# A change to a kernel

A Trainium2 kernel in raw Bass. Each change is traced through the code before it is run; then its result is given, and at the end why.

## The inputs

From the reference program:

~~~python
D_MODEL = 2048
BATCH = 1
SEQ = 256
DEPTH = 1
HEAD_DIM = 128
GRID_W = 64
Q_BLOCK = 128
EPS = 1e-6
A_HEADS = D_MODEL // (2 * HEAD_DIM)
A_KV_HEADS = A_HEADS // 4
A_GROUP = A_HEADS // A_KV_HEADS
A_ROPE_THETA = 10000.0
AXIAL_DIM = HEAD_DIM // 2
B_VDIM = 2 * HEAD_DIM
B_HEADS = D_MODEL // (2 * B_VDIM)
PARTIAL_ROPE_DIM = HEAD_DIM // 4
PARTIAL_ROPE_THETA = 500000.0
A_Q = A_HEADS * HEAD_DIM
A_KV = A_KV_HEADS * HEAD_DIM
B_QK = B_HEADS * 2 * HEAD_DIM
B_V = B_HEADS * B_VDIM
D_IN = A_Q + 2 * A_KV + 2 * B_QK + B_V
D_MIX = A_Q + B_V
D_FF = 5632
DEPTH_2 = 2
CTX_LEN = 256
POOL_WIDTH = D_MODEL // 4
CONV_WIDTH = D_MODEL // 4
NA_WIDTH = D_MODEL - POOL_WIDTH - CONV_WIDTH
MIX_WIDTH = POOL_WIDTH + NA_WIDTH + CONV_WIDTH
POOL_WINDOWS = (2, 4, 8, 16)
POOL_GROUP = POOL_WIDTH // len(POOL_WINDOWS)
NA_HEAD_DIM = 64
NA_HEADS = NA_WIDTH // NA_HEAD_DIM
NA_KH = 8
NA_KW = 16
ROPE_THETA = 10000.0
CONV_K = 31
NORM_EPS = 1e-6
LN_EPS = 1e-5
OFF_A_V = 0
def setup_inputs(seed=0):
    out = dict(first_inputs(seed))
    for name, value in second_inputs(seed + 1).items():
        if name != "x":
            out[name + "_2"] = value
    return out
def setup_inputs(seed=0):
    import zlib
    import numpy as np
    out = dict(_drawn_inputs(seed))
    spreads = {}
    factors = {'ffn1_norm': 5.081,
     'mix_norm': 3.025,
     'a_q_norm': 8.0,
     'a_k_norm': 8.0,
     'b_q_norm': 4.934,
     'b_k_norm': 4.578,
     'b_subln': 5.887,
     'ffn2_norm': 8.0,
     'out_norm': 2.875,
     'ctx_2': 2.794,
     'b_mod_2': 8.0,
     'norm_g_2': 8.0,
     'pool_scale_2': 4.243,
     'na_rpb_2': 24.703,
     'conv_dw_b_2': 57.762,
     'conv_ln_g_2': 42.021,
     'conv_ln_b_2': 64.0,
     'conv_pw_b_2': 60.247,
     'final_norm_g_2': 21.201}
    for name, (base, spread) in spreads.items():
        noise = np.random.default_rng([zlib.crc32(name.encode()), seed]).standard_normal(out[name].shape)
        drawn = base * np.exp(spread * noise) if base else spread * noise
        out[name] = __import__('jax').numpy.asarray(drawn.astype(out[name].dtype))
    for name, factor in factors.items():
        out[name] = (out[name] * factor).astype(out[name].dtype)
    return out
~~~

## The kernel

This version passes the check below. Parts that the changes do not touch are left out, as marked.

~~~python
from contextlib import ExitStack
import numpy as np
import concourse.bass as bass
from concourse import mybir
F32 = mybir.dt.float32
F32R = mybir.dt.float32r
ACT = mybir.ActivationFunctionType
ALU = mybir.AluOpType
AX = mybir.AxisListType.X
P = 128
D = 2048
KT = D // P
# ... lines 13 to 19 left out
A_HEADS, B_HEADS = 8, 4
# ... lines 21 to 67 left out
def build(nc, a, out, xs_dram):
    ctx = ExitStack()
    with ctx:
        sem_names = """raw0 raw1 raw2 raw3 hi_made lo_made pieces_used acc_done acc_taken tp_done tg_full tg_hi
            tg_lo ss_made var_made sd_made const_in rows_in cols_made cols_taken gate_act dve_step
             x_in0 x_in1 x_in2 x_in3 sq_made oh_hi oh_lo rope_in roped qk_ss qk_sd cg_done cg_taken s_done m_ready p_made pn_made
            o_done o_taken lam_e ob_made x4_in xs_out ctx_in c_raw c_again modg0 modg1 modd0 modd1 mod_done silu_c
# ... lines 75 to 78 left out
        S = {n: ctx.enter_context(nc.semaphore(n)) for n in sem_names}
# ... lines 80 to 103 left out
        vd = at("vd", Q + 12 * K1, [P, 2, B_HEADS * L])
        qkT = at("qkT", Q + 36 * K1, [P, 26, L])
        ob = at("ob", Q + 62 * K1, [P, B_HEADS, 2, L])
# ... lines 107 to 172 left out
        obs = keep("obs", [P, 2 * B_HEADS])
# ... lines 174 to 210 left out
        phase("at1", 0, 0, B_HEADS)
# ... lines 212 to 319 left out
        def chunk_pieces(pe, src, nt, p0, kts, bank, free, after=None, before=None, apart=False, between=None):
# ... lines 321 to 404 left out
        def o_total(n):
            return B_HEADS + 8 * (3 if n > 0 else 0) + 8 * (2 if n > 1 else 0)
# ... lines 407 to 418 left out
        def _(sp):
# ... lines 420 to 459 left out
            for ly in range(2):
# ... lines 461 to 489 left out
                sp.wait_ge(S["o_taken"], o_total(ly + 1))
# ... lines 491 to 498 left out
        def _(act):
# ... lines 500 to 768 left out
                    if j in (12, 13):
                        t = j - 12
                        act.wait_ge(S["acc_taken"], phases["ca1"].taken)
                        square(sqj2[:, t], x4[:, 2 + t, 3 * CH:D], ssp[:, 2 + t, 3:4])
                    if j == 15:
                        z_root(2, 4)
                if 16 * c + j == 28:
                    z_take(zst2, 1, 1, 3)
                for n in ctx_kts(16 * c + j):
                    z_hi(phases["n41"], n, (1,))
            units = 0
            cgs = 12
            for ly in range(2):
                nt = NT[ly]
                z_side = (ca0_side, ca1_side)[ly]
                def ca_side(c, j, ly=ly, nt=nt, z_side=z_side):
                    z_side(c, j)
                    ph = phases[f"ca{ly}"]
                    if c in (2, 4) and 5 <= j < 5 + nt:
                        act.wait_ge(S["acc_taken"], ph.taken + c * nt)
                        t = j - 5
                        if c == 2:
                            act.activation(ca[:, 1, t], ca[:, 1, t], ACT.Sigmoid).then_inc(S["sig_made"], 1)
                        else:
                            act.activation(ca[:, 4, t], ca[:, 4, t], ACT.Silu).then_inc(S["ag_made"], 1)
                    if c == 3 and j in (2, 3, 8, 9):
                        k = (2, 3, 8, 9).index(j)
                        if k == 0:
                            act.wait_ge(S["pad_made"], 2 * (ly + 1))
                        act.wait_ge(S["yt_done"], 4 * ly + k + 1)
                        act.activation(yT[:, k, 0:nt // 2, PAD:PAD + L],
                                       tp[k % 2][:, 0:nt * P].rearrange("p (s n) -> p s n", n=L),
                                       ACT.Copy).then_inc(S["yt_taken"], 1)
                    if (c, j) in pool_places(ly)[1]:
                        g = pool_places(ly)[1].index((c, j))
                        act.wait_ge(S["pl_done"], 4 * ly + g + 1)
                        act.activation(pdT[:, g, 0:nt * P], cg[g % 2][:, 0:nt * P], ACT.Copy).then_inc(S["pl_taken"], 1)
                for n in range(LOOK):
                    z_side(0, n)
                stream(phases[f"ca{ly}"].pieces, 5, after=ca_side)
                def gate_c(c, j, ly=ly, nt=nt):
                    if c == 0 and 5 <= j < 5 + nt:
                        act.wait_ge(S["acc_taken"], phases[f"ca{ly}"].taken + 5 * nt)
                        act.activation(gC[:, j - 5], ca[:, 2, j - 5], ACT.Silu).then_inc(S["gc_made"], 1)
                for k, (nm_, _, n_, _) in enumerate(SEGS[ly]):
                    stream(phases[f"s{ly}{nm_}"].pieces, n_, after=gate_c if k == 0 else None)
                U = 6 if nt == 4 else 4
                u0, v0, kinds = units, units // 2, kinds_of(nt)
                act.wait_ge(S["acc_taken"], phases[f"mx{ly}"].taken)
                act.activation(qkvg[:, 3, 0:nt], qkvg[:, 3, 0:nt], ACT.Silu).then_inc(S["gates_made"], 1)
                act.wait_ge(S["z_made"], (5 if ly else 0) + 1)
                act.activation(sv[:, 0:nt], sv[:, 0:nt], ACT.Sqrt).then_inc(S["cf_sd"], 1)
                for t in range(nt):
                    k = (4 if ly else 0) + t
                    act.wait_ge(S["cz_done"], k + 1)
                    if t >= 2:
                        act.wait_ge(S["pw_done"], k - 1)
                    for c in range(4):
                        ins = act.activation(sT[:, t % 2, c * P:(c + 1) * P], cg[t % 2][:, c * P:(c + 1) * P], ACT.Silu,
                                             scale=cvec[:, 8 + 4 * ly + c:9 + 4 * ly + c],
                                             bias=cvec[:, 16 + 4 * ly + c:17 + 4 * ly + c])
                    ins.then_inc(S["s_made"], 1)
                def take_k(p):
                    act.wait_ge(S["cg_done"], cgs + 2 * p + 2)
                    act.activation(Tk[p % 2][:], cg[1][:], ACT.Copy).then_inc(S["cg_taken"], 1)
                def na_exp(u):
                    s = u % 4
                    act.wait_ge(S["m_ready"], 16 + u0 + u + 1)
                    if kinds[u % U][1] < 2:
                        act.activation(pr[:, s], pr[:, s], ACT.Exp, bias=nm4[:, s, 0:1], scale=-1.0,
                                       accum_out=sm4[:, s, 0:1]).then_inc(S["p_made"], 1)
                    else:
                        for t in range(2):
                            cols = slice(t * L, (t + 1) * L)
                            ins = act.activation(pr[:, s, cols], pr[:, s, cols], ACT.Exp, bias=nm4[:, s, t:t + 1], scale=-1.0,
                                                 accum_out=sm4[:, s, t:t + 1])
                        ins.then_inc(S["p_made"], 1)
                def na_pt(u):
                    act.wait_ge(S["pt_done"], u0 + u + 1)
                    act.wait_ge(S["o_done"], 12 + v0 + max(u // 2 - 1, 0))
# ... lines 849 to 862 stand in the diff
                    na_exp(u)
                na_pt(0)
                na_pt(1)
                if G == 2:
                    take_k(1)
                na_groups(step, nt)
                units += 8 * U
                cgs += 16
                def o_hi(n, ly=ly, nt=nt):
                    ph, dst = phases[f"mx{ly}"], hT[0][:, kt_of(n), 0:nt * P]
                    if n in O_TURNED:
                        k = O_TURNED.index(n)
                        act.wait_ge(S["tp_done"], ph.turns + k + 1)
                        act.activation(dst, o_bank(nt, k), ACT.Copy).then_inc(S["tg_hi"], 1)
                    else:
                        act.wait_ge(S["o_taken"], o_total(ly + 1))
                        act.activation(tok_tiles(dst), head_rows(nt, n), ACT.Copy).then_inc(S["tg_hi"], 1)
                def o2_side(c, j, ly=ly, nt=nt):
                    if c == 0 and j < 16:
                        o_hi(j)
                    for i in gate_at(nt, c, j - 6):
                        who, k = strip_of(nt, i)
                        act.wait_ge(S["gs_done"], 8 * ly + i + 1)
                        act.activation(gatb[:, who, k * CH:(k + 1) * CH], cg[i % 2][:], ACT.Copy).then_inc(S["gs_taken"], 1)
                    if c == 0:
                        return
                    for t in range(nt):
                        if j == 5 + 2 * (t // 2) + t % 2:
                            act.wait_ge(S["acc_taken"], phases[f"o2{ly}"].taken + nt * (c - 1) + t + 1)
                            square(sqj2[:, t % 2], x4[:, t, (c - 1) * CH:c * CH], ssp[:, t, c - 1:c])
                    if ly == 0 and j == 10:
                        z_take(zst2, 1, 0, c - 1)
                    if ly == 0 and j == 12:
                        z_take(zst2, 1, 1, c - 1)
                    if c == 3 and j == 14:
                        act.activation(zs[:, 5:6], ones[:, 0:1], ACT.Sqrt)
                    if ly == 0 and c == 3 and j == 15:
                        last_sums(ly, nt)
                        z_take(zst2, 1, 0, 3)
                def last_sums(ly, nt):
                    for t in range(2):
                        act.wait_ge(S["acc_taken"], phases[f"o2{ly}"].taken + 3 * nt + t + 1)
                        square(sqj2[:, t], x4[:, t, 3 * CH:D], ssp[:, t, 3:4])
                    z_root(0, 2)
                for n in range(LOOK):
                    o_hi(n)
                stream(phases[f"o2{ly}"].pieces, 4, last=ly == 1, after=o2_side)
                if ly:
                    last_sums(ly, nt)
            act.wait_ge(S["rs_made"], norms[0])
            act.wait_ge(S["w_made"], x_w[0] + 8)
            act.activation(x4[:, 0], x4[:, 0], ACT.Copy, scale=zs[:, 0:1]).then_inc(S["y_made"], 1)
            act.wait_ge(S["y_made"], 1)
            act.dma_start(out_v[:, 0], x4[:, 0]).then_inc(S["y_out"], 16)
            act.wait_ge(S["y_out"], 32)
        @block.vector
        def _(dve):
            link = Link(dve, S["dve_step"])
            norms = [0, 0]
            sums = [0]
            def group_lo(g, dst, dst_hi, src):
                dve.wait_ge(S["tg_hi"], g + 1)
                dve.tensor_tensor(dst, src, dst_hi, ALU.subtract).then_inc(S["tg_lo"], 1)
            def sum_squares(nt):
                sums[0] += 8
                dve.wait_ge(S["sq_made"], sums[0])
                link(dve.tensor_reduce(ss[:, 0:nt], ssp[:, 0:nt], AX, ALU.add))
                norms[0] += 1
                dve.tensor_scalar(rs[:, 0:nt], ss[:, 0:nt], 1.0 / D, EPS, ALU.mult, ALU.add).then_inc(S["var_made"], 1)
            def reciprocal_root(nt):
                dve.wait_ge(S["sd_made"], norms[0])
                dve.reciprocal(rs[:, 0:nt], sd[:, 0:nt]).then_inc(S["rs_made"], 1)
            def x_lo(ph, v, c):
                for f in range(2):
                    dve.wait_ge(S["tg_hi"], ph.groups + 2 * c + f + 1)
                    for k in range(2):
                        kt = 4 * c + 2 * f + k
                        ins = dve.scalar_tensor_tensor(out=h1[1][:, kt, :], in0=tp[f][:, k * L:(k + 1) * L],
                                                       scalar=vec[:, v * KT + kt:v * KT + kt + 1],
                                                       in1=h1[0][:, kt, :].bitcast(F32), op0=ALU.mult, op1=ALU.subtract)
# ... lines 943 to 1178 left out
            def diff_out(h):
                dve.wait_ge(S["o_done"], 9 + h)
                dve.tensor_copy(ob[:, h], tp[1][:].rearrange("p (t n) -> p t n", n=L)).then_inc(S["o_taken"], 1)
            def diff_squares(h):
                dve.wait_ge(S["o_taken"], h + 1)
# ... lines 1184 to 1375 left out
            for ly in range(2):
# ... lines 1377 to 1446 left out
                U = 6 if nt == 4 else 4
                u0, v0, kinds = units, units // 2, kinds_of(nt)
                dve.wait_ge(S["acc_taken"], phases[f"mx{ly}"].taken)
                cg0 = 12 + 16 * ly
                G = U // 2
# ... lines 1452 to 1475 left out
                def na_gate(g):
                    s, t = 2 * g % 4, kinds[2 * g % U][1]
                    n = 2 if t == 2 else 1
                    dve.wait_ge(S["p_made"], 16 + u0 + 2 * g + 2)
                    wait(dve, "gr_made", v0 + g - 1)
                    link(dve.reciprocal(rr4[:, s:s + 2, 0:n], sm4[:, s:s + 2, 0:n]))
                    for k in range(n):
                        gv = qkvg[:, 3, t + k, g // G * P:(g // G + 1) * P].rearrange("p (e d) -> p e d", d=NA_D)
                        ins = dve.tensor_tensor(gv, gv, rr4[:, s:s + 2, k:k + 1].broadcast_to([P, 2, NA_D]), ALU.mult)
                    ins.then_inc(S["gr_made"], 1)
                def na_out(g):
# ... lines 1487 to 1489 left out
                    block = qkvg[:, 3, t:t + n, g // G * P:(g // G + 1) * P]
                    dve.wait_ge(S["gt_done"], v0 + g + 1)
                    dve.tensor_copy(block, tok_tiles(acc[3][:, cols])).then_inc(S["gt_taken"], 1)
                    dve.wait_ge(S["o_done"], 12 + v0 + g + 1)
                    dve.wait_ge(S["gt_taken"], v0 + g + 1)
                    dve.tensor_tensor(block, tok_tiles(acc[2][:, cols]), block, ALU.mult).then_inc(S["o_taken"], 1)
                def step(g):
                    p = g // G
                    na_gate(g - 1)
                    if g % G == (G - 2) and p < 7:
                        take_q(p + 1)
                    for u in (2 * g + 2, 2 * g + 3):
                        if g + 1 < 8 * G:
# ... lines 1503 to 1534 left out
                if G == 2:
# ... lines 1536 to 1610 left out
        def _(pe):
# ... lines 1612 to 1798 left out
            def diff_values(h):
                pe.wait_ge(S["cg_taken"], 9 + h)
                pe.wait_ge(S["acc_taken"], phases["i1"].taken + (16 if h < 2 else 18))
                if h:
                    pe.wait_ge(S["o_taken"], h)
# ... lines 1804 to 1920 left out
            for ly in range(2):
# ... lines 1922 to 1955 left out
                            ins = pe.matmul(cg[t % 2][:, g * P:(g + 1) * P], pdT[:, g, t * P:(t + 1) * P], wpool[:, g, :],
                                            start=True, stop=True)
                        ins.then_inc(S["py_done"], 1)
                z_stream(phases[f"ca{ly}"], phases[f"n4{ly}"], nt, ca_side)
                pe.wait_ge(S["tg_lo"], phases[f"ca{ly}"].groups)
                before = nt
                for nm_, _, n_, snt in SEGS[ly]:
                    if snt == 2:
                        pair_stream(phases[f"s{ly}{nm_}"], hT_tile, n_, int(nm_ == "q"))
                    else:
                        stream(phases[f"s{ly}{nm_}"], hT_tile, n_, snt, before=before)
                    before = snt
                pe.wait_ge(S["py_taken"], 4 * ly + nt)
                fill(cg[0], 4)
                pe.wait_ge(S["conv_step"], 132 * (ly + 1))
                pe.wait_ge(S["yt_taken"], 4 * (ly + 1))
                for t in range(nt):
                    pe.wait_ge(S["acc_taken"], phases[f"mx{ly}"].taken - 4 + t + 1)
                    for c in range(4):
                        ins = pe.transpose(acc[t][:, c * P:(c + 1) * P], cv[:, c, t * P:(t + 1) * P], ident[:])
                    ins.then_inc(S["cf_done"], 1)
                def normed_turn(t):
                    pe.wait_ge(S["z_made"], (5 if ly else 0) + t + 2)
                    if t >= 2:
                        pe.wait_ge(S["s_made"], (4 if ly else 0) + t - 1)
                    for c in range(4):
                        ins = pe.transpose(cg[t % 2][:, c * P:(c + 1) * P], zb[:, t % 2, c * P:(c + 1) * P], ident[:])
                    ins.then_inc(S["cz_done"], 1)
                def pointwise(t):
                    k = (4 if ly else 0) + t
                    pe.wait_ge(S["s_made"], k + 1)
                    if t >= 2:
                        pe.wait_ge(S["yc_made"], k - 1)
                    for c in range(4):
                        ins = pe.matmul(tp[t % 2][:], sT[:, t % 2, c * P:(c + 1) * P], cpw[:, c, :], start=(c == 0),
                                        stop=(c == 3))
                    ins.then_inc(S["pw_done"], 1)
                U = 6 if nt == 4 else 4
                u0, v0, kinds = units, units // 2, kinds_of(nt)
                G = U // 2
                def staged(p):
                    pe.wait_ge(S["st_dve"], 8 * ly + p + 1)
                    pe.wait_ge(S["cg_taken"], cgs + 2 * p)
                    for m in range(2):
                        for k in range(nt if m == 0 else 4):
                            ins = pe.transpose(cg[m][:, k * P:(k + 1) * P], qkvg[:, m, k, p * P:(p + 1) * P], ident[:])
                        ins.then_inc(S["cg_done"], 1)
                def na_scores(g):
                    pair, t = g // G, kinds[2 * g % U][1]
                    if g % G == 0:
                        pe.wait_ge(S["cg_taken"], cgs + 2 * pair + 2)
                    pe.wait_ge(S["m_ready"], 16 + u0 + 2 * g)
                    q, kk = Tq[pair % 2], Tk[pair % 2]
                    for tt in range(1 if t < 2 else 2):
                        for e in range(2):
                            r = slice(e * NA_D, (e + 1) * NA_D)
                            if t < 2:
                                ins = pe.matmul(acc[e][:], q[r, t * P:(t + 1) * P], kk[r, :], start=True, stop=True)
                            else:
                                ins = pe.matmul(acc[e][:, tt * L:(tt + 1) * L], q[r, L + tt * P:L + (tt + 1) * P],
                                                kk[r, L:2 * L], start=True, stop=True)
                            if t < 2 or tt:
                                ins.then_inc(S["s_done"], 1)
                def na_turn(u):
                    pe.wait_ge(S["p_made"], 16 + u0 + u + 1)
                    pe.wait_ge(S["pt_taken"], max(u0 + u - 1, 0))
                    for j in range(4):
                        src = pr[:, u % 4, j * P:(j + 1) * P] if kinds[u % U][1] < 2 else \
                            pr[:, u % 4, (j % 2) * L + j // 2 * P:(j % 2) * L + j // 2 * P + P]
                        ins = pe.transpose(tp[u % 2][:, j * P:(j + 1) * P], src, ident[:])
                    ins.then_inc(S["pt_done"], 1)
                def na_gate(g):
                    t, c0 = kinds[2 * g % U][1], g % 2 * L
                    pe.wait_ge(S["gr_made"], v0 + g + 1)
                    pe.wait_ge(S["o_taken"], B_HEADS + v0 + max(g - 1, 0))
                    for k in range(2 if t == 2 else 1):
                        ins = pe.transpose(acc[3][:, c0 + k * P:c0 + (k + 1) * P],
                                           qkvg[:, 3, t + k, g // G * P:(g // G + 1) * P], ident[:])
                    ins.then_inc(S["gt_done"], 1)
                def na_values(g):
                    t, c0 = kinds[2 * g % U][1], g % 2 * L
                    w, first, n = (P, 0, 4) if t < 2 else (L, 2, 2)
                    pe.wait_ge(S["pt_taken"], u0 + 2 * g + 2)
                    for j in range(n):
                        for e in range(2):
                            ins = pe.matmul(acc[2][e * NA_D:(e + 1) * NA_D, c0:c0 + w],
                                            qkvg[:, 2, first + j, pair_cols(0, g // G, e * NA_D, NA_D)],
                                            pt[:, (2 * g + e) % 4, j * w:(j + 1) * w], start=(j == 0), stop=(j == n - 1))
                    ins.then_inc(S["o_done"], 1)
                def step(g):
                    p = g // G
                    if g % G == (G - 2) and p < 7:
# ... lines 2048 to 2058 stand in the diff
                    if t + 1 < nt:
                        normed_turn(t + 1)
                    if t == 0:
                        pe.wait_ge(S["cf_in"], 32 * (ly + 1))
                    if t == nt - 1:
                        pe.wait_ge(S["s_made"], (4 if ly else 0) + nt)
                        staged(0)
                    pointwise(t)
                na_scores(0)
                na_scores(1)
                pe.wait_ge(S["yc_made"], (4 if ly else 0) + nt)
                na_turn(0)
                na_turn(1)
                if G == 2:
                    staged(1)
                na_groups(step, nt)
                units += 8 * U
                cgs += 16
                pe.wait_ge(S["pt_taken"], units)
                ring = 8 // nt
                def o_turn(n, ly=ly, nt=nt, ring=ring):
                    ph, kt, k = phases[f"mx{ly}"], kt_of(n), O_TURNED.index(n)
                    if k >= ring:
                        pe.wait_ge(S["tg_lo"], ph.groups + O_TURNED[k - ring] + 1)
                    if k in (2, 3):
                        pe.wait_ge(S["o_taken"], o_total(ly + 1))
                    for t in range(nt):
                        src = ya[:, t, kt * P:(kt + 1) * P] if kt < 4 else gC[:, t, (kt - 12) * P:(kt - 11) * P]
                        ins = pe.transpose(o_bank(nt, k)[:, t * P:(t + 1) * P], src, ident[:])
                    ins.then_inc(S["tp_done"], 1)
                for n in range(ring):
                    o_turn(n)
                def o2_side(c, j, ly=ly, nt=nt, ring=ring, o_turn=o_turn):
                    if c == 0 and j + ring in O_TURNED:
                        o_turn(j + ring)
                    for i in gate_at(nt, c, j - 1):
                        pe.wait_ge(S["gate_diag"], 8 * ly + i + 1)
                        wait(pe, "gs_taken", 8 * ly + i - 1)
                        pe.matmul(cg[i % 2][:], ones[:], dg[:, i % 2], start=True, stop=True).then_inc(S["gs_done"], 1)
                    if ly == 0 and c and j in (8, 10):
                        t0 = j - 8
                        pe.wait_ge(S["acc_taken"], phases["o20"].taken + 4 * (c - 1) + t0 + 2)
                        z_turn(x4, t0, (c - 1) * CH)
                ph = phases[f"o2{ly}"]
                for c in range(4):
                    def free(t, c=c, ph=ph, nt=nt, ly=ly):
                        if c == 0:
                            pe.wait_ge(S["o_taken"], o_total(ly + 1))
                        elif nt == 4:
                            pe.wait_ge(S["acc_taken"], ph.taken + nt * (c - 1) + t + 1)
                        elif c > 1:
                            pe.wait_ge(S["acc_taken"], ph.taken + nt * (c - 2) + t + 1)
                    def x_ready(t):
                        if t == 2:
                            pe.wait_ge(S["acc_taken"], phases["ca1"].taken - 2)
                            z_turn(x4, 0, 3 * CH)
                    b = first_bank(nt, c)
                    chunk_pieces(pe, hT_tile, nt, ph.pieces + 16 * c, 16, acc[b:b + nt], free, lambda j, c=c: o2_side(c, j),
                                 (lambda j, ly=ly: pe.wait_ge(S["tg_lo"], phases[f"mx{ly}"].groups + j + 1))
                                 if c == 0 else None, c == 3, x_ready if c == 3 else None)
                if ly == 0:
                    pe.wait_ge(S["gs_taken"], 8)
                    rows_over(2, 0, 2)
                    fill(cg[1], 4)
        @block.gpsimd
        def _(pool):
            def gain_load(c):
                wait(pool, "w_made", 2 * c)
                pool.dma_start(ogc[:], row_bc(a["out_norm"][0:1, c * CH:(c + 1) * CH], CH)).then_inc(S["og_in"], 16)
            def ctx_load(c):
                if c == 0:
                    pool.wait_ge(S["tg_lo"], phases["d2"].groups)
                else:
                    pool.wait_ge(S["zt_taken"], 2 + 4 * (c - 1))
                    pool.wait_ge(S["sq_made"], 26 + 6 * (c - 1))
                pool.dma_start(cst[:], ctx_v[:, :, c * CH:(c + 1) * CH]).then_inc(S["ctx_in"], 16)
            gain_load(0)
            pool.wait_ge(S["x_in3"], 16)
            for n in range(6 * FC):
                mod_load(pool, n)
# ... lines 2139 to 2189 left out
    arrays.update(cosa=cosa, sina=sina, cosb=cosb, sinb=sinb, cosn=cosn, sinn=sinn, pmat=pool_matrices(),
                  ident=np.eye(P, dtype=np.float32))
# ... lines 2192 to 2198 left out
~~~

## The check

Each version is built for the chip and then run in the instruction-level simulator with its race detector on. The run must end, and the outputs must be finite and agree with the reference within bounds. A version can fail by a data race, a semaphore race, a deadlock, NaN or inf, wrong values, a read of memory that it has not written, or a refusal by the build. The simulator fills memory that was never written with NaN and refuses most reads of bytes that still belong to an earlier tile.

## Change 1, to the kernel above

~~~diff
--- before.py
+++ after.py
@@ -849,14 +849,14 @@
                     act.activation(pt[:, u % 4], tp[u % 2][:], ACT.Copy).then_inc(S["pt_taken"], 1)
                 def step(g):
                     p = g // G
+                    for u in (2 * g - 2, 2 * g - 1):
+                        if g > 1:
+                            na_pt(u)
                     if g % G == (G - 2) and p < 7:
                         take_k(p + 1)
                     for u in (2 * g + 2, 2 * g + 3):
                         if g + 1 < 8 * G:
                             na_exp(u)
-                    for u in (2 * g, 2 * g + 1):
-                        if g < 8 * G:
-                            na_pt(u)
                 G = U // 2
                 take_k(0)
                 for u in range(4):
@@ -2048,11 +2048,11 @@
                         staged(p + 1)
                     if g + 1 < 8 * G:
                         na_scores(g + 1)
+                    na_values(g - 1)
+                    na_gate(g - 1)
                     for u in (2 * g, 2 * g + 1):
                         if g < 8 * G:
                             na_turn(u)
-                    na_gate(g - 1)
-                    na_values(g - 1)
                 fill(cg[0], 6)
                 normed_turn(0)
                 for t in range(nt):
~~~

### Trace

1. The hunks.
 - ScalarE `step(g)`: `na_pt` moves from the end (units 2g, 2g+1) to the front (units 2g-2, 2g-1, only for g > 1). It touches `tp[u % 2]`, `pt[:, u % 4]`, `pt_taken`, and waits on `pt_done` and `o_done`.
 - TensorE `step(g)`: `na_values(g - 1)` and `na_gate(g - 1)` now precede `na_turn(2g)`, `na_turn(2g+1)`, and values now precede gate. It touches `acc[2]`, `acc[3]`, `tp`, `gr_made`, `o_taken`, `gt_done`, `o_done`.

2. Are all units still transposed and copied once? `na_pt(0)` and `na_pt(1)` stand before the loop. The body of `na_groups` is left out. The guards `g < 8 * G` together with calls on `g - 1` fit g = 1..8G. With U = 6, G = 3: g = 1 copies nothing, g = 2 copies 2 and 3, g = 24 copies 46 and 47. Units 0..47 are covered, matching `units += 8 * U`.

3. Is there a cycle? At TensorE step g, `na_values(g-1)` waits `pt_taken >= u0 + 2g`, so `na_pt(2g-1)` must have run. ScalarE does that at the front of its step g. It needs `pt_done` 2g, from TensorE step g-1, and `o_done >= 12 + v0 + g-2`, meaning values 0..g-3. Both are earlier. For g = 2: `pt_done` 4 and `o_done` 12 + v0, available. `na_turn(2g)` needs exp 2g, issued in ScalarE step g-1 or before the loop, and `pt_taken` 2g-1, already met. The last trip, g = 24, needs `pt_taken` 48, from units 46 and 47. No cycle appears in the printed lines.

4. Is `pt` overwritten early? Unit u replaces u-4, belonging to group u//2 - 2. The wait `max(u // 2 - 1, 0)` counts values through that group. Unit 5 waits for one group, values(0), which read slots 0 and 1. Closed.

5. What guards `acc[2]`? `na_values(g)` writes half `c0 = g % 2 * L`, and its only own wait is `pe.wait_ge(S["pt_taken"], u0 + 2 * g + 2)`. The reader is VectorE: `dve.tensor_tensor(block, tok_tiles(acc[2][:, cols]), block, ALU.mult).then_inc(S["o_taken"], 1)`. The release is in TensorE's gate: `pe.wait_ge(S["o_taken"], B_HEADS + v0 + max(g - 1, 0))`, so groups 0..g-2 must be read. Formerly gate(g) stood before values(g), so values(2), which reuses half 0, began only after `o_taken` reached `B_HEADS + v0 + 1`, when out(0) had read half 0.

6. By hand after the change, TensorE step 3: `na_scores(4)`, then `na_values(2)`, then `na_gate(2)`. The latest `o_taken` wait before values(2) is gate(1)'s, with `max(0, 0)`: `B_HEADS + v0`, no group read. A middle trip: values(10) follows gate(9), which asks for 8 groups, out(0..7). Half 0 is last read by out(8). The last, values(23), has only out(0..21) released, while half 1 holds group 21; gate(22) asks for 21 groups, that is out(0..20), so this step's first figure was one too high and out(21) is missing.

7. Could another wait supply it? `pt_taken` comes from ScalarE, whose `na_pt` waits on `o_done`, a TensorE count, not on the VectorE read. `na_scores(g+2)` waits `m_ready` from VectorE's handling of units 2g+2 and 2g+3, in VectorE step g. That orders out(g-2) only by program order, and only if `na_out` sits earlier; the call lies in lines left out. VectorE code such as `wait(dve, "gr_made", v0 + g - 1)` before reusing `rr4` makes same-engine order explicit. With the place of `na_out` unseen, `m_ready` is no certain release.

8. Does the bank matter even if the half is free? Both halves of `acc[2]` fill one 2 KiB bank. The Trainium skill's PSUM page states that a TensorE write and a VectorE read on one bank and quadrant collide, even at disjoint columns. Formerly values(g) also followed gate(g)'s `gr_made >= v0 + g + 1`, raised by VectorE's `na_gate(g)` in its step g+1. Now values(g) may begin after the `m_ready` of VectorE step g, before that `gr_made`; out(g-1) may still be reading the bank's other half. The skipped wait thus loosens this too.

9. Remaining: `acc[3]` keeps its own gate waits. `na_out` waits on both `gt_done` and `o_done`, so swapping them cannot block it. Operands are unchanged and legal.

10. Weighing: no deadlock and no lost unit. The fault that stands is values(g) overwriting or colliding in `acc[2]` with VectorE's read, because the `o_taken` and `gr_made` waits now come after it. The unseen place of `na_out` leaves some doubt. A data race is the forecast.

Verdict before the run: it fails with a data race (chance of passing: 19 in 100).

### Result

The version failed with a data race.

~~~text
PsumBankConflict: PSUM bank conflict (core 0): PE WRITE(acc2) and the earlier DVE READ(acc2) both use PSUM bank 2, partitions 0-31, and nothing orders them: the earlier instruction is DVE instruction #3022 and engine PE is only synchronized with DVE instructions through #3020.
Prior Instruction I-13703 : DVE TensorTensor wait:S[gt_taken]>=1 out=[dt.float32@qkvg_93_set+12288:[[16384, 128], [1, 128]]] in=[dt.float32@acc2_set:[[512, 128], [1, 128]], dt.float32@qkvg_93_set+12288:[[16384, 128], [1, 128]]] op=AluOpType.mult  update:S[o_taken]++1
Current Instruction I-30193 :  PE Matmult wait:S[pt_taken]>=4 out=[dt.float32@acc2_set+256:[[512, 64], [1, 128]]] in=[dt.float32@pt_112_set+1024:[[2048, 128], [1, 128]], dt.float32@qkvg_93_set+8192:[[16384, 128], [1, 64]]] start_tensor_calc=True stop_tensor_calc=False tile_size=(128, 64) tile_position=(0, 0) 
~~~

## Trying a fix

Step 8 found it: `pt_taken>=4` and `acc2_set+256` are TensorE's values(1), half 1; DVE #3022, `gt_taken>=1`, is out(0), half 0, and PE knows DVE only through #3020. Values(g) must await out(g-1); `o_taken` counts that read, which also closes step 6, keeping the new order.

~~~diff
--- before.py
+++ after.py
@@ -2036,4 +2036,5 @@
                     t, c0 = kinds[2 * g % U][1], g % 2 * L
                     w, first, n = (P, 0, 4) if t < 2 else (L, 2, 2)
+                    pe.wait_ge(S["o_taken"], B_HEADS + v0 + g)
                     pe.wait_ge(S["pt_taken"], u0 + 2 * g + 2)
                     for j in range(n):
~~~

The new wait admits values(g) only after out(0..g-1) have read `acc[2]`, so neither half is in use. Out(g-1) needs gate(g-1) and values(g-1), both issued one TensorE step earlier; `gr_made` already forced that order before the change. The base `B_HEADS + v0` is the gate's own. The risk is a cycle through VectorE's left-out lines, or a second hidden race; both look small. Chance of passing: 88 in 100.

The patched version passed the check.

The run confirms that the `o_taken` wait orders the bank's accesses and that no deadlock follows; the patched version was not run on a chip. The patch cures the fault and keeps the new order, giving up only the overlap of values(g) with out(g-1), which the bank forbids. "`gr_made` already forced that order before the change" rests on the left-out place of `na_out`, so it is likely, not shown.

## Why change 1 failed

The rule is the message's, and the Trainium skill's PSUM page agrees: a TensorE write and a VectorE read in one bank and quadrant collide even at disjoint columns, raising an error and mostly giving the reader wrong data. Before the change, `na_gate(g)` ran first, and its `gr_made` wait likely covered out(g-1), since the call of `na_out` is not printed. A run on the chip would go wrong only if the two overlap in time.

The trace in hindsight. The forecast of a data race was right. Step 8 decided it: it names out(g-1) reading the bank's other half and the lost `gr_made` wait.

Steps 5 and 6 stressed overwriting the same half, which the message does not show; for g = 1 no group g-2 exists. Step 6 first said "values(23), has only out(0..21) released"; the value is out(0..20), as the step itself corrects.

Step 7 left open where `na_out` stands, resting on left-out lines. The result shows that no other wait supplied the order for out(0) before values(1). For the same half, step 7 missed a wait: gate(g-1) still stands before values(g) on TensorE, and its `gr_made >= v0 + g` comes from VectorE's step g. If `na_out(g-2)` stands in step g-1, as is likely, that overwrite was ordered even in the failing version, and the "overwriting" of step 10 was no fault. The wait in the patched version covers it in any case, since groups 0 to g-1 include g-2 wherever g is at least 2.

To carry over. When a TensorE write is moved ahead of a neighbour that waits, list every wait it used to inherit, and check every ScalarE or VectorE access to the same PSUM bank and quadrants, not only to the half being written.
